# A change to a kernel

A Trainium2 kernel in raw Bass for eight cores. Each change is traced through the code before it is run; then its result is given, and at the end why.

## The inputs

From the reference program:

~~~python
D_MODEL = 2048
BATCH = 4
SEQ = 2048
DEPTH = 1
DEC_BATCH = 32
DEC_SEQ = 16
PAST_LEN = 4096
CHUNK = 64
Q_BLOCK = 128
EPS = 1e-6
MLA_HEADS = 8
Q_LORA = 512
KV_LORA = 512
NOPE_DIM = 128
ROPE_DIM = 64
V_DIM = 128
ROPE_THETA = 10000.0
MLA_SCALE = (NOPE_DIM + ROPE_DIM) ** -0.5
GLA_HEADS = 4
GLA_DK = 128
GLA_DV = 256
GATE_RANK = 16
GATE_TAU = 16.0
MLA_WIDTH = MLA_HEADS * V_DIM
GLA_WIDTH = GLA_HEADS * GLA_DV
MIX_WIDTH = MLA_WIDTH + GLA_WIDTH
IN_SPLITS = (Q_LORA, KV_LORA, ROPE_DIM, GLA_HEADS * GLA_DK, GLA_HEADS * GLA_DK, GLA_WIDTH, GATE_RANK, GLA_WIDTH)
D_IN = Q_LORA + KV_LORA + ROPE_DIM + 2 * GLA_HEADS * GLA_DK + GLA_WIDTH + GATE_RANK + GLA_WIDTH
D_FF = -(-8 * D_MODEL // (3 * 256)) * 256
PLE_DIM = 256
def setup_inputs(seed: int = 0) -> dict:
    key = jax.random.key(seed)
    ks = jax.random.split(key, 32)
    def nrm(k, shape, scale):
        return jax.random.normal(k, shape, jnp.float32) * scale
    def gain(k, n):
        return 1.0 + 0.05 * jax.random.normal(k, (DEPTH, n), jnp.float32)
    return {
        "x_prompt": nrm(ks[0], (BATCH, SEQ, D_MODEL), 1.0),
        "x_sample": nrm(ks[1], (DEC_BATCH, DEC_SEQ, D_MODEL), 1.0),
        "cache_ckv": nrm(ks[2], (DEPTH, DEC_BATCH, PAST_LEN, KV_LORA), 1.0),
        "cache_krope": nrm(ks[3], (DEPTH, DEC_BATCH, PAST_LEN, ROPE_DIM), 1.0),
        "state_gla": nrm(ks[4], (DEPTH, DEC_BATCH, GLA_HEADS, GLA_DK, GLA_DV), 2.0),
        "p_prompt": nrm(ks[5], (DEPTH, BATCH, SEQ, PLE_DIM), 1.0),
        "p_sample": nrm(ks[6], (DEPTH, DEC_BATCH, DEC_SEQ, PLE_DIM), 1.0),
        "g_pre_mix": gain(ks[7], D_MODEL),
        "w_in": nrm(ks[8], (DEPTH, D_MODEL, D_IN), D_MODEL ** -0.5),
        "g_q": gain(ks[9], Q_LORA),
        "w_uq": nrm(ks[10], (DEPTH, Q_LORA, MLA_HEADS * (NOPE_DIM + ROPE_DIM)), Q_LORA ** -0.5),
        "w_uk": nrm(ks[11], (DEPTH, KV_LORA, MLA_HEADS, NOPE_DIM), KV_LORA ** -0.5),
        "g_kv": gain(ks[12], KV_LORA),
        "w_ga": nrm(ks[13], (DEPTH, GATE_RANK, GLA_HEADS * GLA_DK), GATE_RANK ** -0.5),
        "b_ga": nrm(ks[14], (DEPTH, GLA_HEADS * GLA_DK), 0.1),
        "w_uv": nrm(ks[15], (DEPTH, KV_LORA, MLA_HEADS, V_DIM), KV_LORA ** -0.5),
        "g_gla": gain(ks[16], GLA_DV),
        "w_out": nrm(ks[17], (DEPTH, MIX_WIDTH, D_MODEL), MIX_WIDTH ** -0.5),
        "g_post_mix": gain(ks[18], D_MODEL),
        "g_pre_ffn": gain(ks[19], D_MODEL),
        "w_gate": nrm(ks[20], (DEPTH, D_MODEL, D_FF), D_MODEL ** -0.5),
        "w_up": nrm(ks[21], (DEPTH, D_MODEL, D_FF), D_MODEL ** -0.5),
        "w_down": nrm(ks[22], (DEPTH, D_FF, D_MODEL), D_FF ** -0.5),
        "g_post_ffn": gain(ks[23], D_MODEL),
        "w_ple": nrm(ks[24], (DEPTH, PLE_DIM, D_MODEL), PLE_DIM ** -0.5),
        "w_ple_gate": nrm(ks[25], (DEPTH, D_MODEL, D_MODEL), D_MODEL ** -0.5),
    }
~~~

## The kernel

This version passes the check below. Parts that the changes do not touch are left out, as marked.

~~~python
import numpy as np
import concourse.bass as bass
import concourse.mybir as mybir
from concourse.bass_utils import run_bass_kernel_spmd
from contextlib import ExitStack
F32 = mybir.dt.float32
BF16 = mybir.dt.bfloat16
AF = mybir.ActivationFunctionType
ALU = mybir.AluOpType
D = 2048
NOWN = 1088
NNAT = 2112
# ... lines 13 to 92 left out
def build_program(cf_off, cf_n, cb_off, cb_n):
# ... lines 94 to 98 left out
    x_t = din("x_t", [16, 128, 2048])
    xs_t = din("xs_t", [128, 1024])
    x_ownT = din("x_ownT", [D, NOWN])
    p_ownT = din("p_ownT", [256, NOWN])
    c_tok = din("c_tok", [32, 128, 2048])
    c_ft = din("c_ft", [32, 128, 2048])
    c_rt = din("c_rt", [32, 64, 512])
    st_in = din("st_in", [4, 4, 128, 256])
    constf = din("constf", [128, cf_n])
    constb = din("constb", [128, cb_n])
    ropek = din("ropek", [128, 17 * 128])
    ropeq = din("ropeq", [128, NOWN])
    gvec = din("gvec", [128, 74])
    w_c_t = din("w_c_t", [4, 128, 2048])
    w_kg_t = din("w_kg_t", [128, 1280])
    w_k_t = din("w_k_t", [128, 8192])
    w_v_t = din("w_v_t", [2, 128, 8192])
    w_q_t = din("w_q_t", [128, 8192])
    w_cq_t = din("w_cq_t", [4, 128, 2048])
    w_r_t = din("w_r_t", [8, 128, 2048])
    w_uq_t = din("w_uq_t", [128, 8192])
    w_uk = din("w_uk", [512, 1024])
    w_ukT = din("w_ukT", [128, 4096])
    w_uv = din("w_uv", [512, 1024])
    w_ga = din("w_ga", [17, 512])
    w_out_t = din("w_out_t", [16, 128, 2048])
    w_gu_t = din("w_gu_t", [88, 128, 2048])
    w_down_t = din("w_down_t", [16, 128, 5632])
    w_ple = din("w_ple", [256, D])
    w_pg_t = din("w_pg_t", [16, 128, 2048])
    y_outT = dout("y_outT", [D, NOWN])
    h_dram = nc.dram_tensor("h_dram", [D, NOWN], F32, kind="Internal").ap()
    ckv_outT = dout("ckv_outT", [512, NNAT])
    kr_out = dout("kr_out", [NNAT, 64])
    gp_out = dout("gp_out", [4, 128, 256])
    gs_out = dout("gs_out", [4, 4, 128, 256])
    with ExitStack() as st:
        sem = lambda name: st.enter_context(nc.semaphore(name))
        sems = lambda name, n: [sem(f"{name}{i}") for i in range(n)]
        A = Arena(nc, st, 207 * 1024)
        bank_t = [st.enter_context(nc.psum_tensor(f"ps{i}", [128, 512], F32)) for i in range(8)]
        PS = [b[:, :] for b in bank_t]
        PSB = [b[:, :].bitcast(BF16) for b in bank_t]
        GV = A.alloc((74,), F32)
        ones = A.alloc((128,), BF16)
        mix_at = A.top
        mixT = A.alloc((16, NOWN), BF16)
        D_X = A.top
        D_RING = D_X + 95744
        CF = A.alloc((cf_n,), F32)
        CB = A.alloc((cb_n,), BF16)
        junk = A.alloc((8,), F32)
        onef = A.alloc((8,), F32)
        rcol = A.alloc((17,), F32)
        rcolq = A.alloc((17,), F32)
        ckvT = A.alloc((4, NNAT), BF16)
        kgT = A.alloc((NNAT,), BF16)
        lnv = A.alloc((NOWN,), F32)
        WGA = A.alloc((512,), BF16)
        Sst = A.alloc((4, 256), F32)
        sst_at = A.top - 4096
        def cfv(name, rows=128, c0=0, c1=None):
            o, n = cf_off[name]
            return CF[0:rows, o + c0:o + (n if c1 is None else c1)]
        def cbv(name, rows=128, c0=0, c1=None):
            o, n = cb_off[name]
            return CB[0:rows, o + c0:o + (n if c1 is None else c1)]
        ident = lambda T: cbv("ident", T, 0, T)
        XT0 = A.top
        XTall = A.alloc((16, 16, 128), BF16)
        XTs = A.alloc((16, 64), BF16)
        WK = A.alloc((16, 512), BF16)
        wv_at = A.top
        WV = A.ring(2, (16, 512), BF16)
        wq_at = A.top
        WQ = A.alloc((16, 512), BF16)
        t_at = A.top
        xslot = lambda s: XTall[:, s] if s < 16 else XTs
        xgroup = lambda G, k: XTall[:, 4 * G:4 * G + 4, k, :] if G < 4 else XTs[:, k, :]
        xown = lambda G, k: (XTall.rearrange("p (a two) k t -> p a two k t", two=2)[:, 4 * G:4 * G + 4, 1, k, :]
                             if G < 2 else XTs[:, k, :])
        hole = lambda s, off, shape, dt: A.at(XT0 + s * 4096 + off, shape, dt)
        a_self, d_self = sem("act_step"), sem("dve_step")
        n_self = {"act": 0, "dve": 0}
        stage_end = {e: sem(f"stage_end_{e}") for e in ("act", "dve")}
        s_const, s_cb, s_init = sem("const_loaded"), sem("const_bf16"), sem("zeroed")
        def act_step(inst):
            n_self["act"] += 1
            inst.then_inc(a_self, 1)
            return n_self["act"]
        def dve_step(inst):
            n_self["dve"] += 1
            inst.then_inc(d_self, 1)
            return n_self["dve"]
        def after_stage(e, n):
            e.wait_ge(stage_end["act"], n)
            e.wait_ge(stage_end["dve"], n)
        pa = mix_at
        sqx_r = [A.at(wv_at + 16384 + i * 4096, (16, 128), BF16) for i in range(4)]
        WC = [A.at(pa + 8192 + i * 4096, (16, 128), BF16) for i in range(4)]
        WKG = A.at(pa + 24576, (16, 80), BF16)
        sqc = A.at(pa + 27136, (4, 512), BF16)
        rb_r = [A.at(pa + 31232, (512,), F32), A.at(sst_at, (512,), F32)]
        CBf = A.at(wv_at, (cb_n,), F32)
        ROPK = A.at(wq_at, (17, 128), F32)
        krf_r = [A.at(wq_at + 8704 + i * 1024, (4, 64), F32) for i in range(2)]
        kgb_r = [A.at(wq_at + 10752 + i * 640, (4, 80), BF16) for i in range(2)]
        rtc = A.at(wq_at + 12032, (4, 64), F32)
        rts = A.at(wq_at + 13056, (4, 64), F32)
        fnc = A.at(wq_at + 14080, (512,), F32)
        cf_r = [[A.at(x + m * 2048, (512,), F32) for m in range(4)] for x in (t_at, pa)]
        GRP = [(4 * G, 4, 128) for G in range(4)] + [(16, 1, 64)]
        W_OF = [512] * 4 + [64]
        s_x, s_wkg, s_wl = sems("x_loaded", 8), sem("kg_w_loaded"), sems("w_loaded", 16)
        s_wc, s_wk, s_wv, s_wq = s_wl[0:4], s_wl[4], s_wl[5:7], s_wl[7]
        s_sq, s_xss, s_rb, s_xg = sem("x_squared"), sem("x_sum_done"), sem("x_rstd_ready"), sem("x_gained")
        s_cm, s_sqc, s_csum, s_ct1, s_fn = (sem("ckv_done"), sem("ckv_squared"), sem("ckv_sum_done"), sem("ckv_var_ready"),
                                           sem("ckv_rms"))
        s_cfd, s_cb2, s_kg, s_kgb, s_kgt, s_kgT = (sem("ckv_normed"), sem("ckvT_ready"), sem("kg_done"), sem("kg_bf16"),
# ... lines 218 to 225 stand in the diff
                t0, w = s0 * 128, W_OF[G]
                e.wait_ge(s_kgb, G + 1)
                if ns > 1:
                    dst = kr_out[t0:t0 + w, :].rearrange("(s t) c -> t s c", t=128)
                    e.dma_start(out=dst, in_=krf_r[G % 2]).then_inc(s_kst[G % 2], 16)
                else:
                    e.dma_start(out=kr_out[t0:t0 + w, :], in_=krf_r[G % 2][0:T, 0, :]).then_inc(s_kst[G % 2], 16)
                for m in range(4):
                    e.wait_ge(s_cfd, 4 * G + m + 1)
                    e.dma_start(out=ckv_outT[m * 128:(m + 1) * 128, t0:t0 + w],
# ... lines 236 to 246 stand in the diff
            for s in range(4, 16):
                e.dma_start(out=xslot(s), in_=tile(x_t[s])).then_inc(s_x[3 + s // 4], 16)
            e.dma_start(out=XTs, in_=tile(xs_t)).then_inc(s_x[7], 16)
            e.dma_start(out=WK, in_=tile(w_k_t)).then_inc(s_wk, 16)
            e.wait_ge(s_cb, 1)
            for i in range(2):
                if i:
                    e.wait_ge(s_xss, 17)
                e.dma_start(out=WV[i], in_=tile(w_v_t[i])).then_inc(s_wv[i], 16)
            e.wait_ge(s_kst[0], 48)
            e.wait_ge(s_kst[1], 32)
            e.wait_ge(s_cfd, 20)
            e.wait_ge(s_kgt, 5)
            e.dma_start(out=WQ, in_=tile(w_q_t)).then_inc(s_wq, 16)
        def keys_transposed(e, G):
            s0, ns, T = GRP[G]
            e.wait_ge(s_kgb, G + 1)
            if G:
                e.wait_ge(s_kgT, G)
            for j in range(ns):
# ... lines 267 to 275 stand in the diff
                        e.wait_ge(s_ct1, G)
                        e.wait_ge(s_rb, G)
                    for k in range(16):
                        i = e.matmul(PS[4][:, j * 128:j * 128 + T], lhsT=ones, rhs=sqx_r[s % 4][:, k, 0:T], start=j == 0 and k == 0,
                                     stop=k == 15, skip_group_check=True)
# ... lines 281 to 291 stand in the diff
                    for k in range(16):
# ... lines 293 to 298 stand in the diff
                if G:
                    e.wait_ge(s_kgb, G)
                for j in range(ns):
                    e.matmul(PS[6][0:T, 400 + j:401 + j], lhsT=rb_r[G % 2][:, j * 128:j * 128 + T], rhs=onef[:, 0:1],
                             start=j == 0, stop=True, skip_group_check=True)
                for j in range(ns):
                    for k in range(16):
                        i = e.matmul(PS[6][0:T, j * 80:(j + 1) * 80], lhsT=xslot(s0 + j)[:, k, :], rhs=WKG[:, k, :],
                                     start=False, stop=k == 15, skip_group_check=True)
                i.then_inc(s_kg, 1)
            def latent_sums(G):
                w = W_OF[G]
                if G:
                    e.wait_ge(s_ct1, G)
                for m in range(4):
                    e.wait_ge(s_sqc, 4 * G + m + 1)
# ... lines 315 to 324 stand in the diff
                keys_gates(G)
                if G < 4:
                    x_sums(G + 1)
        def pa_act(e):
            def square(G, j):
                s0, ns, T = GRP[G]
                s = s0 + j
                if G == 0:
                    e.wait_ge(s_x[j], 16)
                elif j == 0:
                    e.wait_ge(s_x[3 + G], 16 * ns)
                if s >= 4:
                    e.wait_ge(s_xss, s - 3)
                e.activation(out=sqx_r[s % 4][:, :, 0:T], in_=xslot(s), func=AF.Square).then_inc(s_sq, 1)
            for j in range(4):
                square(0, j)
            for G, (s0, ns, T) in enumerate(GRP):
                w = W_OF[G]
                rb = rb_r[G % 2][:, 0:w]
                e.wait_ge(s_xss, s0 + ns)
                if G >= 2:
                    e.wait_ge(s_kg, G - 1)
                k = act_step(e.activation(out=rb, in_=PS[4][:, 0:w], func=AF.Ln, scale=1.0 / D, bias=EPS))
                e.wait_ge(a_self, k)
                if G < 4:
                    k = act_step(e.copy(out=lnv[:, 2 * G * 128:(2 * G + 2) * 128].rearrange("p (a t) -> p a t", t=128),
                               in_=rb.rearrange("p (a two t) -> p a two t", two=2, t=128)[:, :, 1, :]))
                else:
                    k = act_step(e.copy(out=lnv[:, 1024:1088], in_=rb))
                e.wait_ge(a_self, k)
                e.activation(out=rb, in_=rb, func=AF.Exp, scale=-0.5).then_inc(s_rb, 1)
                for m in range(4):
                    e.wait_ge(s_cm, 4 * G + m + 1)
# ... lines 358 to 369 stand in the diff
        def pa_dve(e):
            def gains(G, lo, hi):
                for s in range(GRP[G][0] + lo, GRP[G][0] + hi):
                    e.wait_ge(s_sq, s + 1)
                    for k in range(16):
                        x = xslot(s)[:, k, :]
                        i = e.tensor_scalar(out=x, in0=x, scalar1=GV[:, k:k + 1], scalar2=None, op0=ALU.mult)
                    i.then_inc(s_xg, 1)
            e.memset(ones, 1.0).then_inc(s_init, 1)
            e.memset(onef, 0.0).then_inc(s_init, 1)
            e.memset(WGA, 0.0).then_inc(s_init, 1)
# ... lines 381 to 394 stand in the diff
                e.wait_ge(s_rb, G + 1)
                k = dve_step(e.tensor_copy(out=fnc[:, 0:w], in_=PS[5][:, 0:w]))
# ... lines 397 to 404 stand in the diff
                    e.wait_ge(s_cst[G % 2], 64 * (G // 2))
# ... lines 406 to 411 stand in the diff
                e.wait_ge(d_self, k)
                if G == 0:
                    e.wait_ge(s_rope, 16)
                if G >= 2:
                    e.wait_ge(s_kgt, G - 1)
                    e.wait_ge(s_kst[G % 2], 16 * (G // 2))
                for j in range(ns):
                    P, r = PS[6][0:T, j * 80:(j + 1) * 80], rcol[0:T, s0 + j:s0 + j + 1]
                    tab = ROPK[0:T, s0 + j, :]
                    e.tensor_scalar(out=kgb[0:T, j, 64:80], in0=P[:, 64:80], scalar1=r, scalar2=None, op0=ALU.mult)
                    e.scalar_tensor_tensor(out=rtc[0:T, j, :], in0=P[:, 0:64], scalar=r, in1=tab[:, 0:64], op0=ALU.mult,
                                           op1=ALU.mult)
                    e.scalar_tensor_tensor(out=rts[0:T, j, 0:32], in0=P[:, 32:64], scalar=r, in1=tab[:, 64:96], op0=ALU.mult,
                                           op1=ALU.mult)
                    k = dve_step(e.scalar_tensor_tensor(out=rts[0:T, j, 32:64], in0=P[:, 0:32], scalar=r, in1=tab[:, 96:128],
                                                        op0=ALU.mult, op1=ALU.mult))
                e.tensor_scalar(out=rcolq[0:T, s0:s0 + ns], in0=rcol[0:T, s0:s0 + ns], scalar1=DKS, scalar2=None, op0=ALU.mult)
                e.wait_ge(d_self, k)
                k = dve_step(e.tensor_tensor(out=krf[0:T, 0:ns, :], in0=rtc[0:T, 0:ns, :], in1=rts[0:T, 0:ns, :], op=ALU.add))
                e.wait_ge(d_self, k)
                e.tensor_copy(out=kgb[0:T, 0:ns, 0:64], in_=krf[0:T, 0:ns, :]).then_inc(s_kgb, 1)
                e.wait_ge(s_kgt, G + 1)
                e.tensor_copy(out=kgT[0:80, s0 * 128:s0 * 128 + w], in_=PSB[7][0:80, 0:w]).then_inc(s_kgT, 1)
        ab = A.at(t_at, (512,), F32)
        la = A.at(t_at + 2048, (512,), F32)
        lah = A.at(t_at + 4096, (512,), BF16)
        lal = A.at(t_at + 5120, (512,), BF16)
        E2 = A.at(t_at + 6144, (512,), F32)
        eb_r = [A.at(t_at + 8192 + i * 64, (16,), F32) for i in range(2)]
        rcm = A.at(t_at + 8320, (4,), F32)
        E1 = A.at(mix_at, (512,), F32)
        E3 = A.at(mix_at + 2048, (512,), F32)
        kt_r = [A.at(mix_at + 4096 + i * 1024, (512,), BF16) for i in range(2)]
        qt = A.at(mix_at + 6144, (512,), BF16)
        Sbf = A.at(mix_at + 7168, (4, 256), BF16)
        vb_r = [A.at(mix_at + 9216 + i * 2048, (1024,), BF16) for i in range(2)]
        kq = A.at(mix_at + 13312, (1024,), BF16)
        at = A.at(mix_at + 15360, (4, 128), BF16)
        sqo = hole(0, 0, (2, 512), BF16)
        rso = hole(0, 2048, (512,), F32)
        Ssm = [hole(2 + 2 * (g % 2), 0, (4, 256), F32) for g in range(4)]
        Ssmb = [hole(10 + 2 * (g // 2), g % 2 * 2048, (4, 256), BF16) for g in range(4)]
        khm = hole(14, 0, (4, 512), BF16)
        own = lambda s: s % 2 == 1 or s == 16
        TOK = lambda s: 128 if s < 16 else 64
        n_own = lambda s: sum(1 for x in range(s + 1) if own(x))
        n_up = lambda s: 2 if s < 16 else 8
        PR = []
        for s in range(17):
            PR += [("k", s), ("v0", s), ("v1", s)]
            if s >= 1:
                PR += [("u", s - 1, i) for i in range(n_up(s - 1))]
            if own(s):
                PR.append(("q", s))
        PR += [("c", v) for v in range(4)] + [("u", 16, i) for i in range(4)] + [("c", v) for v in range(4, 8)]
        PR += [("u", 16, i) for i in range(4, 8)] + [("c", v) for v in range(8, 12)]
        PR += [("r", v) for v in range(24)] + [("n", v) for v in range(24)]
        p_at = {x: i for i, x in enumerate(PR)}
        pbank = lambda key: PS[p_at[key] % 3]
        n_v = lambda s, i: 2 * s + i + 1
        n_S = lambda s, i: 2 * s + i + 1
        s_gate, s_ln, s_la, s_cs, s_ec, s_E, s_eb = (sem("gate_done"), sem("gate_ln"), sem("la_ready"), sem("cumsum_done"),
                                                     sem("decay_cols_done"), sem("decay_ready"), sem("eb_ready"))
        s_p, s_kt, s_vb, s_qt = sem("proj_done"), sem("k_decayed"), sem("v_ready"), sem("q_decayed")
        s_tr, s_kq, s_A, s_at, s_sb = sem("qk_transposed"), sem("qkT_ready"), sem("attn_done"), sem("attn_masked"), sem("state_bf16")
        s_o, s_sqo, s_so, s_rso, s_mx = sem("o_done"), sem("o_squared"), sem("o_sum_done"), sem("o_rms"), sem("o_mixed")
        s_S, s_Ss, s_sm, s_gst = sem("state_added"), sem("state_scaled"), sems("smp_state_loaded", 4), sem("gla_stored")
        s_smb = sem("smp_state_bf16")
        def g_sp(e):
            for m in range(2):
                e.wait_ge(s_p, p_at[("v1", 2 + 2 * m)] + 1)
                e.dma_start(out=Ssm[m], in_=st_in[m].rearrange("h d v -> d h v")).then_inc(s_sm[m], 16)
            e.wait_ge(s_Ss, 8)
            e.dma_start(out=gp_out.rearrange("h d v -> d h v"), in_=Sst).then_inc(s_gst, 16)
            for g in range(4):
                e.wait_ge(s_S, n_S(16, 2 * g + 1))
                e.dma_start(out=gs_out[g].rearrange("h d v -> d h v"), in_=Ssm[g]).then_inc(s_gst, 16)
                if g < 2:
                    e.wait_ge(s_gst, 32 + 16 * g)
                    e.dma_start(out=Ssm[g + 2], in_=st_in[g + 2].rearrange("h d v -> d h v")).then_inc(s_sm[g + 2], 16)
# ... lines 492 to 510 left out
        def g_pe(e):
            def proj(name, s, w):
                T = TOK(s)
                ring_wait(e, (name, s))
                for k in range(16):
                    i = e.matmul(pbank((name, s))[0:T, :], lhsT=xslot(s)[:, k, :], rhs=w[:, k, :], start=k == 0, stop=k == 15,
# ... lines 517 to 596 left out
            def update(s, lo=0, hi=None):
# ... lines 598 to 600 left out
                for i_ in range(lo, n_up(s) if hi is None else hi):
# ... lines 602 to 614 left out
            e.wait_ge(s_cfd, 20)
# ... lines 616 to 757 left out
        def g_dve(e):
# ... lines 759 to 808 left out
            def state_add(s, lo=0, hi=None):
                e.wait_ge(s_eb, s + 1)
                for i_ in range(lo, n_up(s) if hi is None else hi):
# ... lines 812 to 891 left out
        s_bf, s_cqc, s_rsq = sem("own_free"), sem("cq_copied"), sem("rstd_own_ready")
        s_cqs, s_cqv, s_cqr, s_cqn = sem("cq_sum_done"), sem("cq_var_ready"), sem("cq_rms"), sem("cq_normed")
        s_silr = sem("r_silu")
        s_tr2, s_rg, s_px, s_qr = sem("r_scaled"), sem("r_gated"), sem("q_rope_done"), sem("q_rope_ready")
# ... lines 896 to 920 left out
        def own_latents(e, lo, hi):
            for v in range(lo, hi):
# ... lines 923 to 938 left out
        def own_squares(e, lo, hi):
            for v in range(lo, hi):
# ... lines 941 to 955 left out
        def own_copies(e, lo, hi):
            for v in range(lo, hi):
# ... lines 958 to 971 left out
        def own_normed(e, gi):
# ... lines 973 to 975 left out
            for m in range(4):
                i = e.scalar_tensor_tensor(out=c_qnT[:, m, t0:t0 + N], in0=cqf_r[gi % 2][m][:, 0:N], scalar=GV[:, 32 + m:33 + m],
# ... lines 978 to 1021 left out
        def q_dve(e):
# ... lines 1023 to 1034 left out
            for v in range(24):
# ... lines 1036 to 1040 left out
                e.scalar_tensor_tensor(out=m, in0=sgb_r[v % 2][:, 0:N], scalar=GV[:, 36 + f % 2:37 + f % 2], in1=m,
# ... lines 1042 to 1104 left out
        for t, (a, s) in enumerate(SETS):
            if t + 3 < NS:
                ring_use.append(("sc", t + 3))
            if expand_after(a, s) is not None:
                ring_use.append(("ex", a // 2 + 1, expand_after(a, s)))
            x = step_after(a, s)
            if x is not None:
# ... lines 1112 to 1119 left out
        s_qlat, s_qs, s_qm = sem("qlat_done"), sem("qlat_ready"), sem("q_new_ready")
        s_ex, s_exK, s_exV = sem("expanded"), sem("K_ready"), sem("V_ready")
        s_sc, s_exp, s_msk, s_pv, s_fin = sem("scores_done"), sem("exp_ready"), sem("masked"), sem("pv_done"), sem("mla_mixed")
        s_ofr, s_sfr, s_rl = sem("o_copied"), sem("sum_logged"), sem("sum_inverse_ready")
        s_ct, s_T, s_tA, s_tD = sems("cache_loaded", 4), sem("transposed"), sem("trans_copied_act"), sem("trans_copied_dve")
        s_cT = sems("cacheT_loaded", 3)
        s_ssc, s_nb, s_sP, s_al = sem("smp_scores_done"), sem("smp_max_ready"), sem("smp_exp_ready"), sem("smp_alpha_ready")
        s_pvs, s_acc, s_son, s_uv, s_uvA = (sem("smp_pv_done"), sem("smp_acc_ready"), sem("smp_on_ready"), sem("smp_uv_done"),
                                           sem("smp_mixed"))
# ... lines 1129 to 1165 left out
        def c_pe(e):
# ... lines 1167 to 1181 left out
            def scores(t):
                a, s = SETS[t]
                v, h, lo = v_at[("sc", t)], a // 2, lo_of(a, s)
# ... lines 1185 to 1187 left out
                e.matmul(SC[v % 4][:, lo:512], lhsT=K_r[h % 2][:, ks], rhs=q_nopeT[:, h, q_cols(a, s)], start=True, stop=False,
                         skip_group_check=True)
                e.matmul(SC[v % 4][:, lo:512], lhsT=kgT[:, ks], rhs=q_ropeT[:, h, q_cols(a, s)], start=False,
                         stop=True, skip_group_check=True).then_inc(s_sc, 1)
            def pv(t):
                a, s = SETS[t]
                h, lo, last = a // 2, lo_of(a, s), s == 8 * (a % 2) + 7
# ... lines 1195 to 1203 left out
                p = P_r[t % 4][:, lo:512]
                e.matmul(PS[3][:, lo:512], lhsT=V_r[h % 2][:, s, :], rhs=p, start=s == 0, stop=last, skip_group_check=True)
                e.matmul(PS[4][:, lo:512], lhsT=cbv("ones0") if s == 0 else ones, rhs=p, start=s == 0, stop=last, skip_group_check=True).then_inc(s_pv, 1)
# ... lines 1207 to 1241 left out
            def sample_values(x):
                s_ = seq_ending(x)
                if s_ is not None:
# ... lines 1245 to 1264 left out
            def sample_outputs(x):
                s_ = seq_ending(x)
                if s_ is not None:
# ... lines 1268 to 1297 left out
            for t, (a, s) in enumerate(SETS):
# ... lines 1299 to 1301 left out
                if expand_after(a, s) is not None:
                    expand(a // 2 + 1, expand_after(a, s))
                if step_at(t) is not None:
                    sample_step(step_at(t))
                if step_at(t - 1) is not None:
                    sample_values(step_at(t - 1))
                if step_at(t - 2) is not None:
# ... lines 1309 to 1318 left out
        trans_of_end = lambda x: [u_at[("OT", seq_ending(x))]] if seq_ending(x) is not None else []
        def c_act(e):
            def exp_set(t):
                a, s = SETS[t]
                lo, v = lo_of(a, s), v_at[("sc", t)]
# ... lines 1324 to 1326 left out
                e.activation(out=P_r[t % 4][:, lo:512], in_=SC[v % 4][:, lo:512], func=AF.Exp,
# ... lines 1328 to 1363 left out
            def sample_outputs(x):
                s_ = seq_ending(x)
                if s_ is not None:
# ... lines 1367 to 1378 left out
            for t, (a, s) in enumerate(SETS):
# ... lines 1380 to 1384 left out
                if k is not None and k < 4:
                    k_copy(a // 2 + 1, k)
                if step_at(t) is not None:
                    sample_step(step_at(t))
                if step_at(t - 1) is not None:
                    sample_values(step_at(t - 1))
                if step_at(t - 2) is not None:
                    sample_outputs(step_at(t - 2))
            e.wait_ge(s_pv, NS)
            e.copy(out=junk[:, 0:1], in_=GV[:, 0:1]).then_inc(stage_end["act"], 1)
        def c_dve(e):
# ... lines 1396 to 1474 left out
            for t, (a, s) in enumerate(SETS):
# ... lines 1476 to 1482 left out
                if k is not None and k >= 4:
                    v_copy(a // 2 + 1, k)
                if step_at(t) is not None:
                    sample_step(step_at(t))
                if step_at(t - 1) is not None:
# ... lines 1488 to 1519 left out
        abr = lambda lo, hi: [(d, c) for d in range(lo, hi) for c in "ABR"]
        skew = lambda lo, hi: [(d, "A") for d in range(lo, hi)] + [(d, c) for d in range(lo, hi) for c in "BR"]
# ... lines 1522 to 1531 left out
        before = [max([u for u in range(t) if place[u] == place[t]], default=-1) for t in range(152)]
# ... lines 1533 to 1541 left out
        s_plw = sem("ple_loaded")
        n_loads = lambda p: w_loads_before(p) + sum(1 for t in range(152) if place[t] == p)
        s_wd, s_om, s_ev, s_sum = sem("d_w_done"), sem("out_done"), sem("out_copied"), sem("sum_done")
        s_rs, s_h, s_hsq, s_hsum, s_f = sem("rstd_ready"), sem("h_ready"), sem("h_squared"), sem("h_sum_done"), sem("f_ready")
        s_xr, s_hst = sems("res_loaded", 5), sem("h_stored")
        s_ff, s_silu, s_gu = sem("ff_done"), sem("silu_ready"), sem("gated_ready")
        s_om2, s_ev2, s_sum2, s_h2, s_h2b = (sem("down_done"), sem("down_copied"), sem("sum2_done"), sem("h2_ready"),
                                             sem("h2_bf16"))
        s_g, s_sig, s_gz, s_y, s_ys = sem("pg_done"), sem("sig_ready"), sem("pg_free"), sem("y_ready"), sem("y_stored")
# ... lines 1551 to 1560 left out
        def d_sp(e):
            def res_load(n, src):
                cs, w = gcols(n)
                j = x_sem(n) if src is x_ownT else n % 4
                e.dma_start(out=x_place(n)[:, 0:w] if src is x_ownT else hr_r[j][:, 0:w],
# ... lines 1566 to 1620 left out
        def d_pe(e):
            def sums_at(seq, ix):
                lo = max([x for x in range(ix) if seq[x][1] != "R"], default=0)
                return range(lo, ix)
# ... lines 1625 to 1732 left out
        def d_act(e):
            def rstd(r, parts, lo, hi):
# ... lines 1735 to 1737 left out
                e.activation(out=r[:, lo:hi], in_=r[:, lo:hi], func=AF.Exp, scale=-0.5).then_inc(s_rs, 1)
# ... lines 1739 to 1748 left out
            def evac(seq, ix, view, om, w_done, ring, done, copied):
# ... lines 1750 to 1755 left out
                if seq is WSEQ and c == "B" and d >= 7:
# ... lines 1757 to 1821 left out
        def d_dve(e):
            def scaled(n, view, g0, rstd, r):
                e.wait_ge(s_rs, r)
                return dve_step(e.scalar_tensor_tensor(out=view(n), in0=view(n), scalar=GV[:, g0 + n % 16:g0 + n % 16 + 1],
# ... lines 1826 to 1831 left out
            def h_tiles(lo, hi, r):
                k = scaled(lo, hview, 38, rs, r)
                for n in range(lo, hi):
                    k2 = scaled(n + 1, hview, 38, rs, r) if n + 1 < hi else 0
                    residual(n, k, hview, x_place(n), x_sem(n), x_loads(n), s_h)
                    k = k2
            def h2_tiles(lo, hi, r):
                k = scaled(lo, foview, 54, rs2, r)
                for n in range(lo, hi):
                    k2 = scaled(n + 1, foview, 54, rs2, r) if n + 1 < hi else 0
                    residual(n, k, foview, hr_r[n % 4], n % 4, h_loads(n), s_h2)
                    k = k2
            def f_tiles(lo, r):
                e.wait_ge(s_rs, r)
                for n in range(lo, lo + 16):
                    i = e.scalar_tensor_tensor(out=fT[:, n % 16, gcols(n)[0]], in0=hview(n),
                                               scalar=GV[:, 16 + n % 16:17 + n % 16], in1=rs_of(n), op0=ALU.mult, op1=ALU.mult)
# ... lines 1849 to 1921 left out
def _prep_inputs(inp):
# ... lines 1923 to 1931 left out
    gvec = np.concatenate([g("g_pre_mix").reshape(16, 128).T, g("g_pre_ffn").reshape(16, 128).T,
# ... lines 1933 to 1941 left out
    shared = {
        "gvec": f32(gvec),
# ... lines 1944 to 1955 left out
    for c in range(8):
# ... lines 1957 to 1962 left out
        m["x_t"] = f32(slots.reshape(16, 128, 16, 128).transpose(0, 3, 2, 1).reshape(16, 128, 2048))
# ... lines 1964 to 1985 left out
def kernel(**inp):
# ... lines 1987 to 1989 left out
    R = res.results
# ... lines 1991 to 2016 left out
~~~

## The check

Each version is built for the chip and then run in the instruction-level simulator with its race detector on. The run must end, and the outputs must be finite and agree with the reference within bounds. A version can fail by a data race, a semaphore race, a deadlock, NaN or inf, wrong values, a read of memory that it has not written, or a refusal by the build. The simulator fills memory that was never written with NaN and refuses most reads of bytes that still belong to an earlier tile.

## Change 1, to the kernel above

~~~diff
--- before.py
+++ after.py
@@ -218,8 +218,9 @@
                                                    sem("kg_transposed"), sem("kgT_ready"))
         s_cst, s_kst, s_rope = sems("ckv_stored", 2), sems("kr_stored", 2), sem("rope_table_loaded")
         def pa_sp(e):
+            e.dma_start(out=GV, in_=gvec).then_inc(s_const, 16)
+            e.wait_ge(s_sq, 3)
             e.dma_start(out=CBf, in_=constb).then_inc(s_const, 16)
-            e.dma_start(out=GV, in_=gvec).then_inc(s_const, 16)
             e.dma_start(out=CF, in_=constf).then_inc(s_const, 16)
             e.dma_start(out=ROPK, in_=ropek.rearrange("p (s c) -> p s c", c=128)).then_inc(s_rope, 16)
             for G, (s0, ns, T) in enumerate(GRP):
@@ -236,11 +237,12 @@
                                 in_=cf_r[G % 2][m][:, 0:w]).then_inc(s_cst[G % 2], 16)
         def pa_pool(e):
             tile = lambda w: w.rearrange("p (k c) -> p k c", k=16)
+            for s in range(2):
+                e.dma_start(out=xslot(s), in_=tile(x_t[s])).then_inc(s_x[s], 16)
             for m in range(4):
-                if m < 2:
-                    for s in (2 * m, 2 * m + 1):
-                        e.dma_start(out=xslot(s), in_=tile(x_t[s])).then_inc(s_x[s], 16)
                 e.dma_start(out=WC[m], in_=tile(w_c_t[m])).then_inc(s_wc[m], 16)
+            for s in range(2, 4):
+                e.dma_start(out=xslot(s), in_=tile(x_t[s])).then_inc(s_x[s], 16)
             e.dma_start(out=WKG, in_=tile(w_kg_t)).then_inc(s_wkg, 16)
             e.wait_ge(s_init, 3)
             e.dma_start(out=WGA[64:81, :], in_=w_ga).then_inc(s_wkg, 16)
@@ -267,9 +269,9 @@
                 i = e.transpose(out=PSB[7][0:80, j * 128:j * 128 + T], in_=kgb_r[G % 2][0:T, j, :], identity=ident(T))
             i.then_inc(s_kgt, 1)
         def pa_pe(e):
-            def x_sums(G):
+            def x_sums(G, lo=0, hi=None):
                 s0, ns, T = GRP[G]
-                for j in range(ns):
+                for j in range(lo, ns if hi is None else hi):
                     s = s0 + j
                     e.wait_ge(s_sq, s + 1)
                     if j == 0 and G:
@@ -281,11 +283,8 @@
                     i.then_inc(s_xss, 1)
             def latents(G):
                 for m in range(4):
-                    if G == 0:
-                        e.wait_ge(s_wc[m], 16)
-                    else:
-                        e.wait_ge(s_cfd, 4 * (G - 1) + m + 1)
-                    if G and m == 2:
+                    e.wait_ge(s_cfd, 4 * (G - 1) + m + 1)
+                    if m == 2:
                         if G == 1:
                             e.wait_ge(s_cb, 1)
                         keys_transposed(e, G - 1)
@@ -293,6 +292,15 @@
                         i = e.matmul(PS[m][:, 0:W_OF[G]], lhsT=WC[m][:, k, :], rhs=xgroup(G, k), start=k == 0, stop=k == 15,
                                      skip_group_check=True)
                     i.then_inc(s_cm, 1)
+            def first_latents(s, n):
+                e.wait_ge(s_xg, s + n)
+                for m in range(4):
+                    e.wait_ge(s_wc[m], 16)
+                    for k in range(16):
+                        i = e.matmul(PS[m][:, s * 128:(s + n) * 128], lhsT=WC[m][:, k, :], rhs=XTall[:, s:s + n, k, :],
+                                     start=s == 0 and k == 0, stop=k == 15, skip_group_check=True)
+                    if s + n == 4:
+                        i.then_inc(s_cm, 1)
             def keys_gates(G):
                 s0, ns, T = GRP[G]
                 e.wait_ge(s_rb, G + 1)
@@ -315,10 +323,15 @@
                     i = e.matmul(PS[5][:, 0:w], lhsT=ones, rhs=sqc[:, m, 0:w], start=m == 0, stop=m == 3, skip_group_check=True)
                 i.then_inc(s_csum, 1)
             e.wait_ge(s_init, 5)
-            x_sums(0)
+            x_sums(0, 0, 2)
+            first_latents(0, 2)
+            x_sums(0, 2, 4)
+            first_latents(2, 1)
+            first_latents(3, 1)
             for G in range(5):
                 e.wait_ge(s_xg, sum(GRP[g][1] for g in range(G + 1)))
-                latents(G)
+                if G:
+                    latents(G)
                 latent_sums(G)
                 if G == 0:
                     e.wait_ge(s_wkg, 32)
@@ -358,12 +371,17 @@
                     if G:
                         e.wait_ge(s_csum, G)
                     e.activation(out=sqc[:, m, 0:w], in_=PS[m][:, 0:w], func=AF.Square).then_inc(s_sqc, 1)
-                    if G < 4 and m < GRP[G + 1][1]:
+                    if 0 < G < 4 and m < GRP[G + 1][1]:
                         square(G + 1, m)
+                if G == 0:
+                    square(1, 0)
                 e.wait_ge(s_ct1, G + 1)
                 k = act_step(e.activation(out=fnc[:, 0:w], in_=fnc[:, 0:w], func=AF.Ln, scale=1.0 / 512, bias=EPS2))
                 e.wait_ge(a_self, k)
                 e.activation(out=fnc[:, 0:w], in_=fnc[:, 0:w], func=AF.Exp, scale=-0.5).then_inc(s_fn, 1)
+                if G == 0:
+                    for j in range(1, 4):
+                        square(1, j)
                 for m in range(4):
                     e.wait_ge(s_cfd, 4 * G + m + 1)
                     e.copy(out=ckvT[:, m, s0 * 128:s0 * 128 + w], in_=cf_r[G % 2][m][:, 0:w]).then_inc(s_cb2, 1)
@@ -381,14 +399,16 @@
             e.memset(kgT[64:128, :], 1.0).then_inc(s_init, 1)
             e.wait_ge(s_init, 2)
             e.memset(onef[0:1, :], 1.0).then_inc(s_init, 1)
+            e.wait_ge(s_const, 16)
+            gains(0, 0, 4)
             e.wait_ge(s_const, 48)
             e.tensor_copy(out=CB, in_=CBf).then_inc(s_cb, 1)
-            gains(0, 0, 4)
             for G, (s0, ns, T) in enumerate(GRP):
                 w = W_OF[G]
                 n = GRP[G + 1][1] if G < 4 else 0
+                n0 = 1 if G == 0 else n - 1
                 if n > 1:
-                    gains(G + 1, 0, n - 1)
+                    gains(G + 1, 0, n0)
                 e.wait_ge(s_csum, G + 1)
                 if G:
                     e.wait_ge(s_cfd, 4 * G)
@@ -397,8 +417,8 @@
                 e.wait_ge(d_self, k)
                 e.scalar_tensor_tensor(out=fnc[:, 0:w], in0=PS[4][:, 0:w], scalar=EPS * 512 / D, in1=fnc[:, 0:w], op0=ALU.mult,
                                        op1=ALU.add).then_inc(s_ct1, 1)
-                if n:
-                    gains(G + 1, n - 1, n)
+                if n and G:
+                    gains(G + 1, n0, n)
                 e.wait_ge(s_fn, G + 1)
                 if G >= 2:
                     e.wait_ge(s_cb2, 4 * (G - 1))
@@ -406,6 +426,8 @@
                 for m in range(4):
                     e.scalar_tensor_tensor(out=cf_r[G % 2][m][:, 0:w], in0=PS[m][:, 0:w], scalar=GV[:, 70 + m:71 + m],
                                            in1=fnc[:, 0:w], op0=ALU.mult, op1=ALU.mult).then_inc(s_cfd, 1)
+                if G == 0:
+                    gains(1, n0, n)
                 e.wait_ge(s_kg, G + 1)
                 krf, kgb = krf_r[G % 2], kgb_r[G % 2]
                 k = dve_step(e.tensor_copy(out=rcol[0:T, s0:s0 + ns], in_=PS[6][0:T, 400:400 + ns]))
~~~

### Trace

1. Hunks in diff order.
 - `pa_sp`: the GV load moves first, then `e.wait_ge(s_sq, 3)`, then CBf and CF. All three loads increment `s_const` by 16.
 - `pa_pool`: x slots 0 and 1, four WC tiles, then slots 2 and 3; semaphores `s_x[0..3]` and `s_wc[0..3]`.
 - `x_sums`: gains `lo, hi`; bank PS[4], `s_sq`, `s_xss`.
 - `latents`: loses its G == 0 branch; banks PS[0..3], `s_cfd`.
 - `first_latents`: new; reads XTall and WC, writes PS[0..3], uses `s_xg`, `s_wc`, `s_cm`.
 - PE main: sums 0-1, latents 0-1, sums 2-3, latents 2, latents 3, and `latents(G)` only for G > 0.
 - `pa_act`: for G = 0 the next group's squares split into one before the `s_ct1` wait and three after `s_fn`.
 - `pa_dve`: new `e.wait_ge(s_const, 16)`, then `gains(0, 0, 4)`, then the old wait for 48 and the CB copy. For G = 0 the gains of group 1 split into slot 4 early and slots 5-7 after the `s_cfd` steps.

2. PSUM in `first_latents`. Can `start=s == 0 and k == 0` spoil the later column ranges? For m = 0, s = 0, n = 2, the k = 0 matmul clears the bits of bank 0 and writes columns 0:256; k = 1..15 accumulate. For s = 2, columns 256:384 have clear bits, so k = 0 overwrites and k = 1..15 add; s = 3 does the same on 384:512. The Trainium skill's PSUM page gives this as a sound idiom for groups on disjoint columns, with `first_mm` issued only on the first matmul in the bank. The four banks are separate, so the start for m = 1 does not reach bank 0. Output widths are 256, 128, 128, and rhs is [128, n, 128], matching. Sound.

3. Readers of those banks. `s_cm` rises only where `s + n == 4`, once per m, so to 4 in all. ACT for G = 0 waits `s_cm >= m + 1` and reads PS[m] while PE writes a later bank. The count of 4 agrees with `4 * G + m + 1` for later groups. The count holds.

4. Slots read by `first_latents`. `e.wait_ge(s_xg, s + n)` gives 2, 3, 4. DVE increments `s_xg` once per slot in order, on that slot's sixteenth multiply. Each multiply follows `e.wait_ge(s_sq, s + 1)`, so the in-place write follows ACT's read. WC[m] is covered by `s_wc[m]`. PS[4] takes sums 0-1 and later 2-3 with only slot 0 starting the bank (`j == 0 and k == 0`), and ACT reads after `s_xss >= 4`. No hole there.

5. Could the new order deadlock? SP issues GV with no wait. Pool loads the x slots with no wait. ACT's squares 0..3 need only `s_x`, so `s_sq` reaches 4 and SP goes on to CBf and CF. DVE needs `s_const` 16, then runs the gains for slots 0-3, so PE's `s_xg` waits are met. DVE's 48 follows from SP. No cycle at the start.

6. The G = 0 trip on ACT and DVE. ACT: squares of PS[0..3], `square(1, 0)` (slot 4, needing `s_x[4]` at 64 and `s_xss >= 1`), then a wait for `s_ct1 >= 1`. DVE: `gains(1, 0, 1)` needs `s_sq >= 5`, which slot 4 gives; then `s_csum >= 1`, `s_rb >= 1`, `s_ct1`, and a wait on `s_fn`. ACT does Ln, Exp (`s_fn` = 1), then squares slots 5-7 with `s_xss` 2..4 already met. DVE writes cf (`s_cfd` 4), then `gains(1, 1, 4)` needs `s_sq` 6..8, which ACT gives without waiting on DVE. PE runs `keys_gates(0)` after `s_rb`, then `x_sums(1)` with `s_ct1 >= 1`. `s_xg` reaches 8 before `latents(1)` needs it. For G = 1, `n0 = 3`, and the old split returns; for G = 4, n = 0 and neither branch runs. Progress is complete.

7. The new wait on `s_const`. Which increments can satisfy `e.wait_ge(s_const, 16)`? Three loads feed that semaphore: GV, CBf, CF. The wait is meant for GV alone. That requires GV's completion, or better DVE's wait itself, to precede CBf's issue. The only line between them on SP is `e.wait_ge(s_sq, 3)`. `s_sq` is raised by ACT's Square on slots 0, 1, 2. In `square(0, j)` the wait is `e.wait_ge(s_x[j], 16)`; x slots are loaded by Pool from `x_t`. Neither the squares nor those loads wait on `s_const` or read GV; the `s_xss` wait applies only for s >= 4. DVE's own signals do not enter either: `s_sq` 3 can be reached with DVE still in its memsets.

8. Is an order available from the queue? GV and CBf are both issued from SP. The DMA page of the Trainium skill says completion is not FIFO per issuing engine, and that two DMAs in flight sharing one semaphore let a wait for the first's count pass on increments of the second. So, with slots 0-2 squared and GV still partly in flight, CBf is issued and its increments add in: say 10 from GV and 6 from CBf make 16. CF can add too. `gains(0, 0, 4)` then reads `GV[:, k:k + 1]` with GV not wholly landed. That GV is issued early and is only [128, 74] makes this unlikely in time, but no wait excludes it.

9. Did the earlier code have the same exposure? There the first wait was 48, the total of all three loads, which only their full completion meets. The intermediate value 16 is new. By contrast `s_kst[G % 2]` and `s_cst[G % 2]` are intermediate waits, but the next increment there follows work that comes after the wait (krf of G = 2 is written after the wait for 16, and its store needs `s_kgb`). `s_const` has no such link.

10. Remaining places. The Pool reorder only permutes loads with their own semaphores. CBf is still read after 48, and WV[0] overwrites it only after `s_cb`. `keys_transposed(0)` still waits `s_cb`. ROPK loads later, but `s_rope` 16 still guards it. No SBUF is added.

11. Weighing. PSUM bits, counts and progress hold. The one fault is that DVE's wait for 16 on `s_const` can be met by GV's increments or those of CBf or CF, whose issue is not ordered after GV's completion or after the wait. A race detector that follows orderings finds this regardless of timing, as a semaphore race; the unordered GV read is its consequence. The forecast is a failure as a semaphore race.

Verdict before the run: it fails with a semaphore race (chance of passing: 10 in 100).

### Result

The version failed with a semaphore race.

~~~text
SemaphoreRace: SP (I-48) increments semaphore 104:const_loaded from 16 to 32 and is not ordered after DVE (I-18715)'s wait for it >= 16, which can be met by SP (I-46) (incremented it to 16) and also by this update: on hardware the wait may pass after either.
~~~

## Trying a fix

Steps 7 to 9 found this fault. SP (I-46) is the `GV` load, which takes `const_loaded` to 16; SP (I-48) is the `CBf` load, which takes it to 32; DVE (I-18715) is `e.wait_ge(s_const, 16)`. A repair must order I-48 after I-46's completion, so SP waits for 16 itself.

~~~diff
--- before.py
+++ after.py
@@ -221,4 +221,5 @@
             e.dma_start(out=GV, in_=gvec).then_inc(s_const, 16)
             e.wait_ge(s_sq, 3)
+            e.wait_ge(s_const, 16)
             e.dma_start(out=CBf, in_=constb).then_inc(s_const, 16)
             e.dma_start(out=CF, in_=constf).then_inc(s_const, 16)
~~~

With SP waiting for 16, only `GV` can supply the count that the DVE wait needs; the increments of `CBf` and `CF` come after those it counted. The wait for 48 is still the full total. `GV` is issued before any wait, so SP cannot deadlock there, and neither a semaphore nor memory is added. The remaining risk is a second fault hidden by the first, perhaps among left-out lines; the printed counts and banks show none. Chance of passing: 90 in 100.

The patched version passed the check.

The pass confirms that with SP's wait for 16 the detector finds no race on `s_const` and no second fault shows; it was not run on a chip. The patch cures the fault, giving up only the overlap of `GV` in flight with the loads that SP issues next (`CBf`, `CF` and `ROPK`). "A repair must order I-48 after I-46's completion" is too strong: ordering I-48 after DVE's wait, as step 7 allows, would also do.

## Why change 1 failed

On a semaphore that only DMAs raise, a wait for at least a count is safe from a further increment only if that increment is ordered after the wait, or after the increments that the wait counted. The DMA page of the Trainium skill gives the hardware side: DMAs in flight on one semaphore can fill each other's count. Before the change the first wait shown was for the sum of all three loads, so no partial count mattered. A chip is exposed too: mixed engine completions could let the gains read GV stale. How often that would happen there was not run.

The trace in hindsight. The forecast was right. Steps 7 and 8 decided it: `s_sq` depends on `s_x` alone for slots 0 to 2, and SP issue order is not completion order. Step 9 correctly explains why the wait for 48 was safe.

Steps 2 to 4 hold on recount, and step 5's "Pool loads the x slots with no wait" holds for slots 0 to 3, which are the ones it needs; slots 4 to 15 are loaded after `e.wait_ge(s_init, 3)`.

The failing result confirms the race and settles none of the other counts. The patched version's pass leaves the changes traced in steps 2 to 4 and 6 untouched, and is consistent with their closings in the simulator only.

To carry over. When a load is moved ahead and waited for at a partial count of a semaphore that later loads also raise, check that each later load's issue is ordered after that wait or after the completion of the loads it counts; queue order on one issuing engine does not supply this.
